# A change to a kernel

A Trainium2 kernel in raw Bass. Each change is traced through the code before it is run; then its result is given, and at the end why.

## The inputs

From the reference program:

~~~python
D_MODEL = 1024
BATCH = 1
SEQ = 1024
DEPTH = 2
DEC_BATCH = 8
DEC_SEQ = 8
PAST_LEN = 1024
PAGE_SIZE = 128
RWKV_HEAD = 64
RWKV_HEADS = D_MODEL // RWKV_HEAD
DECAY_LORA = 64
ICL_LORA = 64
GN_EPS = 64e-5
ATT_HEAD_DIM = 64
ATT_HEADS = D_MODEL // ATT_HEAD_DIM
ATT_KV_HEADS = 4
ATT_GROUP = ATT_HEADS // ATT_KV_HEADS
WINDOW = 128
BLOCK = WINDOW
ATT_SCALE = ATT_HEAD_DIM ** -0.5
NEG = -1e30
N_A = (DEPTH + 1) // 2
N_B = DEPTH // 2
ALPHA = (2 * DEPTH) ** 0.25
BETA = (8 * DEPTH) ** -0.25
LN_EPS = 1e-5
kernel_name = 'rwkv7_swa_sink_alibi_deepnorm_step'
_drawn_inputs = setup_inputs
def setup_inputs(seed: int = 0) -> dict:
    key = jax.random.key(seed)
    ks = jax.random.split(key, 26)
    f32 = jnp.float32
    D, H, N = D_MODEL, RWKV_HEADS, RWKV_HEAD
    HQ, HKV = ATT_HEADS * ATT_HEAD_DIM, ATT_KV_HEADS * ATT_HEAD_DIM
    wb = min(WINDOW, PAST_LEN)
    nrm = lambda k, shape, s: s * jax.random.normal(k, shape, f32)
    att_cols = jnp.concatenate([jnp.ones((HQ + HKV,), f32), jnp.full((HKV,), BETA, f32), jnp.ones((HQ,), f32)])
    return {
        'x_prompt': nrm(ks[0], (BATCH, SEQ, D), 1.0),
        'x_sample': nrm(ks[1], (DEC_BATCH, DEC_SEQ, D), 1.0),
        'state_wkv': nrm(ks[2], (N_A, DEC_BATCH, H, N, N), 0.3),
        'state_shift': nrm(ks[3], (N_A, DEC_BATCH, D), 1.0),
        'cache_win_k': nrm(ks[4], (N_B, DEC_BATCH, wb, ATT_KV_HEADS, ATT_HEAD_DIM), 1.0),
        'cache_win_v': nrm(ks[5], (N_B, DEC_BATCH, wb, ATT_KV_HEADS, ATT_HEAD_DIM), 1.0),
        'ln_g': 1.0 + nrm(ks[6], (DEPTH, D), 0.05),
        'ln_b': nrm(ks[7], (DEPTH, D), 0.02),
        'rwkv_mu': jax.random.uniform(ks[8], (N_A, 6, D), f32),
        'rwkv_w_in': nrm(ks[9], (N_A, 4, D, D), D ** -0.5) * jnp.array([1.0, 1.0, BETA, 1.0], f32)[None, :, None, None],
        'rwkv_w0': jax.random.uniform(ks[10], (N_A, D), f32, -6.0, 1.0),
        'rwkv_w1': nrm(ks[11], (N_A, D, DECAY_LORA), D ** -0.5),
        'rwkv_w2': nrm(ks[12], (N_A, DECAY_LORA, D), 0.5 * DECAY_LORA ** -0.5),
        'rwkv_a0': nrm(ks[13], (N_A, D), 0.3),
        'rwkv_a1': nrm(ks[14], (N_A, D, ICL_LORA), D ** -0.5),
        'rwkv_a2': nrm(ks[15], (N_A, ICL_LORA, D), 0.5 * ICL_LORA ** -0.5),
        'rwkv_k_k': 0.85 + nrm(ks[16], (N_A, D), 0.05),
        'rwkv_k_a': 1.0 + nrm(ks[17], (N_A, D), 0.05),
        'rwkv_r_k': nrm(ks[18], (N_A, H, N), 0.1),
        'rwkv_gn_g': 1.0 + nrm(ks[19], (N_A, D), 0.05),
        'rwkv_gn_b': nrm(ks[20], (N_A, D), 0.02),
        'rwkv_w_out': nrm(ks[21], (N_A, D, D), BETA * D ** -0.5),
        'att_w_in': nrm(ks[22], (N_B, D, 2 * HQ + 2 * HKV), D ** -0.5) * att_cols,
        'att_sinks': nrm(ks[23], (N_B, ATT_HEADS), 1.0),
        'att_w_out': nrm(ks[24], (N_B, HQ, D), BETA * HQ ** -0.5),
    }
def setup_inputs(seed=0):
    import zlib
    import numpy as np
    out = dict(_drawn_inputs(seed))
    spreads = {}
    factors = {'rwkv_r_k': 3.05, 'rwkv_gn_g': 6.909, 'rwkv_gn_b': 26.897, 'att_sinks': 63.059}
    for name, (base, spread) in spreads.items():
        noise = np.random.default_rng([zlib.crc32(name.encode()), seed]).standard_normal(out[name].shape)
        drawn = base * np.exp(spread * noise) if base else spread * noise
        out[name] = __import__('jax').numpy.asarray(drawn.astype(out[name].dtype))
    for name, factor in factors.items():
        out[name] = (out[name] * factor).astype(out[name].dtype)
    return out
~~~

## The kernel

This version passes the check below. Parts that the changes do not touch are left out, as marked.

~~~python
from contextlib import ExitStack
import numpy as np
import concourse.bass as bass
from concourse import mybir
F32 = mybir.dt.float32
F32R = mybir.dt.float32r
ALU = mybir.AluOpType
ACT = mybir.ActivationFunctionType
AX = mybir.AxisListType.X
D = 1024
DT = D // 128
SEQ, NB, NT = 1024, 8, 8
N = SEQ + NB * NT
TILES = SEQ // 128
H, HD = 16, 64
C = 64
KVH, G = 4, 4
# ... lines 18 to 26 left out
class Tensors:
# ... lines 28 to 39 left out
    def sb(self, name, *shape, dtype=F32):
        return self.stack.enter_context(self.nc.sbuf_tensor(f"{self.stage}_{name}", list(shape), dtype))
    def ps(self, name, *shape):
        return self.stack.enter_context(self.nc.psum_tensor(f"{self.stage}_{name}", list(shape), F32))
    def sem(self, name):
        self.sems.append(self.nc.alloc_semaphore(f"{self.stage}_{name}"))
        return self.sems[-1]
# ... lines 47 to 52 left out
HALF_K = N // 4
def mixed_projections(nc, group, a, scr, keep, outp):
    with Tensors(nc, "mix", group) as m:
        mu, rest_mu, w0, a0 = m.sb("mu", 128, 6, DT), m.sb("rest_mu", 128, 6, DT), m.sb("w0", 128, DT), m.sb("a0", 128, DT)
        k_k, k_a, r_k = m.sb("k_k", 128, DT), m.sb("k_a", 128, DT), m.sb("r_k", 128, DT)
        headsum, headpick, ident, tiny = m.sb("headsum", 128, 128), m.sb("headpick", 128, 2), m.sb("ident", 128, 128), m.sb("tiny", 128, 1)
# ... lines 59 to 61 left out
        high, low = (m.sb(x, 128, DT, N, dtype=F32R) for x in ("high", "low"))
# ... lines 63 to 78 left out
        scaled, mixed, rounded, split, freed = (m.sem(x) for x in ("scaled", "mixed", "rounded", "split", "freed"))
        w_rounded, w_copied, w_split, acc_made, evacuated = (m.sem(x) for x in ("w_rounded", "w_copied", "w_split", "acc_made", "evacuated"))
        v_turned, v_kept, hid_acc, hid_made = (m.sem(x) for x in ("v_turned", "v_kept", "hid_acc", "hid_made"))
# ... lines 82 to 88 left out
        V, R, K, G_ = range(4)
# ... lines 90 to 94 left out
        VEC = 8
# ... lines 96 to 189 left out
            def _(pool):
                for j in range(DT):
                    pool.wait_ge(decayed, 3 * j + 1)
                    prompt, sample = both(decay[:, j % 2, 1])
                    pool.memset(prompt.rearrange("p (c t) -> p c t", t=C)[:, :, 0:1], 1.0).then_inc(ones_set, 1)
                    pool.memset(sample[:, :, 0:1], 1.0).then_inc(ones_set, 1)
            @block.tensor
            def _(pe):
                def turn_values(n):
                    s = n % 2
                    if n == 0:
                        pe.wait_ge(small_loaded, SMALLS)
                    pe.wait_ge(evacuated, 3 * n + 3)
                    for k in range(2):
                        for t in range(4):
                            cols = slice(512 * k + 128 * t, 512 * k + 128 * t + 128)
                            mm = pe.transpose(acc[:, s, k, 128 * t:128 * t + 128], out[:, s, cols], ident[:])
                        mm.then_inc(v_turned, 1)
                    pe.transpose(acc[0:64, s, 2, 0:128], out[:, s, SEQ:N], ident[:]).then_inc(v_turned, 1)
# ... lines 209 to 581 left out
def delta_rule(nc, group, a, scr, keep, outp, ahead):
    with Tensors(nc, "delta", group) as m:
        kr, bk = m.sb("kr", 128, 4, 2, DT, 64), m.sb("bk", 128, 2, 2, DT, 64)
        grams = m.sb("grams", 128, 3, DT, 4, 64)
        v_rows = m.sb("v_rows", 128, 3, DT, 64)
        rows, end_diag = m.sb("rows", 128, 2, 2, DT, 64), m.sb("end_diag", 128, DT, 64)
# ... lines 588 to 596 left out
        gate, gated = m.sb("gate", 128, 2, DT, 64), m.sb("gated", 128, 2, DT, 64)
# ... lines 598 to 600 left out
        block_ones, ident, unit64 = m.sb("block_ones", 128, 128), m.sb("ident", 128, 128), m.sb("unit64", 128, 64)
# ... lines 602 to 612 left out
        v_loaded, gate_loaded = [m.sem(f"v_loaded{k}") for k in range(3)], [m.sem(f"gate_loaded{k}") for k in range(2)]
        y_stored, s_loaded, s_stored = [m.sem(f"y_stored{k}") for k in range(2)], m.sem("s_loaded"), m.sem("s_stored")
        gram_made, gram_kept, small_made, coeff_made, picked, spread = (m.sem(x) for x in (
            "gram_made", "gram_kept", "small_made", "coeff_made", "picked", "spread"))
# ... lines 617 to 622 left out
        bonus_made, y_made, normed, y_squared, y_rooted, y_turned, y_gated = (m.sem(x) for x in (
            "bonus_made", "y_made", "normed", "y_squared", "y_rooted", "y_turned", "y_gated"))
# ... lines 625 to 627 left out
        SAMPLE = 2 * TILES
        NORM, SOLVE = 7, 15
# ... lines 630 to 642 left out
        with nc.Block() as block:
# ... lines 644 to 760 left out
            def _(pe):
# ... lines 762 to 782 left out
                def turn_rows(c, k):
# ... lines 784 to 789 left out
                    slot = c % 2 if c < SAMPLE else (c + 1) % 2
# ... lines 791 to 960 left out
            def _(act):
# ... lines 962 to 1031 left out
            def _(dve):
# ... lines 1033 to 1047 left out
                def solve_blocks(c):
                    at = SOLVE * c
                    dve.wait_ge(spread, c + 1)
                    blocks = lm_bank[1][:, :].rearrange("p (u j n) -> p u j n", u=8, j=8)
# ... lines 1052 to 1060 left out
                    src = solved[:].rearrange("p u (o n) -> p u o n", o=1).broadcast_to([128, 8, 8, 8])
                    sel = block_mask[:, :].rearrange("p (u b n) -> p u b n", u=1, n=1).broadcast_to([128, 8, 8, 8])
                    dve.tensor_tensor(inv[:, c % 2, 1].rearrange("p u (b n) -> p u b n", b=8), src, sel, ALU.mult).then_inc(solved_wide, 1)
                def add_grown(c, lev):
                    for g in range(2):
# ... lines 1066 to 1068 left out
                        src = grown_bank[g][:, :].rearrange("p (k j n) -> p k j n", k=2, j=4)[:, k]
# ... lines 1070 to 1076 left out
                def centre_y(c):
                    at, y_in = NORM * c, wide_bank[:, :].rearrange("p (j n) -> p j n", j=DT)
# ... lines 1079 to 1084 left out
                def sum_squares(c):
                    at = NORM * c
                    dve.wait_ge(y_squared, c + 1)
                    dve.tensor_reduce(stat[:, 1], y2[:], AX, ALU.add).then_inc(normed, 1)
                def scale_y(c):
                    at, y = NORM * c, wide_bank[:, :].rearrange("p (j n) -> p j n", j=DT)
# ... lines 1091 to 1153 left out
ROW_TILES = TILES + 1
# ... lines 1155 to 1158 left out
def project_and_norm(nc, group, a, stage, weights, layer, x, parts, w, w_raw, w_raw_loaded, lines, y_tiles, x_rows, o, store, follow):
    with Tensors(nc, stage, group) as m:
        high, low = parts
        work, gain, shift, ident = lines["work"], lines["gain"], lines["shift"], lines["ident"]
        sums, less_mean, squares, root, scale = (m.sb(x, 128, ROW_TILES) for x in ("sums", "less_mean", "squares", "root", "scale"))
        eps = m.sb("eps", 128, 1)
        acc = [m.ps(f"acc{k}", 128, 512) for k in range(4)]
        turn = [m.ps(f"turn{k}", 128, 512) for k in range(4)]
# ... lines 1167 to 1170 left out
        acc_made, added, summed, centred, squared, rooted, inverted, gained, normed = (m.sem(x) for x in (
            "acc_made", "added", "summed", "centred", "squared", "rooted", "inverted", "gained", "normed"))
        turned, high_kept, low_kept, stored = (m.sem(x) for x in ("turned", "high_kept", "low_kept", "stored"))
        with nc.Block() as block:
            @block.sync
            def _(sp):
                def load_y(t):
                    if t >= 2:
                        sp.wait_ge(r_low, t - 1)
                    n = 128 if t < TILES else NB * NT
                    sp.dma_start(work[:, t % 2].rearrange("p (d n) -> p d n", d=DT)[:, :, 0:n], y_tiles[t, :, :, 0:n]).then_inc(y_loaded[t % 2], 16)
                def load_x(k):
                    half, part = k // 3, k % 3
                    cols = slice(HALF * half, HALF * half + HALF)
                    tiles = 3 if part < 2 else 2
                    src = x_rows[384 * part:384 * part + 128 * tiles, cols].rearrange("(t p) c -> p t c", p=128)
                    sp.dma_start(x[:, 3 * part:3 * part + tiles, cols], src).then_inc(x_loaded[k], 16)
                    if part == 2:
                        sp.dma_start(x[:, TILES, cols], x_rows[N - 128:N, cols]).then_inc(x_loaded[k], 16)
                if y_tiles is not None:
                    load_y(0)
                    load_y(1)
                    for k, t in enumerate((2, 5, 8)):
                        load_x(k)
                        for later in range(t, min(t + 3, ROW_TILES)):
                            load_y(later)
                        if k == 0:
                            sp.wait_ge(w_low, DT)
                            sp.dma_start(w_raw[:], weights[1]).then_inc(w_raw_loaded, 16)
                    for k in range(3, 6):
                        load_x(k)
                else:
                    sp.wait_ge(w_low, DT)
                    sp.dma_start(w_raw[:], weights[1]).then_inc(w_raw_loaded, 16)
                for dst, src in ((gain, a["ln_g"][layer]), (shift, a["ln_b"][layer]), (ident, a["ident"])):
                    sp.dma_start(dst[:], src).then_inc(lines_loaded, 16)
                if follow is not None:
                    sp.wait_ge(acc_made, ROW_TILES)
                    follow["load_first"](sp)
                    sp.wait_ge(acc_made, 2 * ROW_TILES)
                    sp.wait_ge(normed, ROW_TILES)
                    follow["sync"](sp)
                if store is not None:
                    for t in range(ROW_TILES):
                        sp.wait_ge(normed, t + 1)
                        store(sp, t, stored)
                    sp.wait_ge(stored, 16 * ROW_TILES)
            @block.gpsimd
            def _(pool):
                pool.memset(eps[:], LN_EPS).then_inc(eps_set, 1)
                if follow is not None:
                    follow["pool"](pool)
            @block.tensor
            def _(pe):
                def project(half, t):
                    n = ROW_TILES * half + t
                    if half == 0:
                        pe.wait_ge(r_high, t + 1)
                    if n >= 4:
                        pe.wait_ge(added, n - 3)
                    for k, (part, weight) in enumerate(((high, 0), (low, 0), (high, 1))):
                        if half == 0 and k == 1:
                            pe.wait_ge(r_low, t + 1)
                        for d in range(DT):
                            if t == 0 and k == 0:
                                pe.wait_ge(w_high, DT * half + d + 1)
                            if t == 0 and k == 2:
                                pe.wait_ge(w_low, DT * half + d + 1)
                            mm = pe.matmul(acc[n % 4][:], part[:, d, standing(t)], w[half][weight][:, d, :], start=k == 0 and d == 0, stop=k == 2 and d == DT - 1)
                    mm.then_inc(acc_made, 1)
                def turn_rows(t):
                    pe.wait_ge(normed, t + 1)
                    for g in range(2):
                        if t >= 2:
                            pe.wait_ge(low_kept, 2 * (t - 2) + g + 1)
                        for j in range(4):
                            d = 4 * g + j
                            mm = pe.transpose(turn[2 * (t % 2) + g][:, 128 * j:128 * j + 128], x[:, t, 128 * d:128 * d + 128], ident[:])
                        mm.then_inc(turned, 1)
                for t in range(ROW_TILES):
                    project(0, t)
                for t in range(ROW_TILES):
                    project(1, t)
                    if follow is not None and t >= 2:
                        if t == 2:
                            pe.wait_ge(lines_loaded, 48)
                        turn_rows(t - 2)
                if follow is not None:
                    banks = (acc[2], acc[0], acc[1]), (acc[3], turn[2], turn[3])
                    def between(k):
                        if k < 2:
                            turn_rows(TILES - 1 + k)
                    def ready(k):
                        pe.wait_ge(added, 2 * ROW_TILES)
                        pe.wait_ge(low_kept, (6, 12, 18)[k])
                    follow["tensor"](pe, banks, turn[0:2], ready, between)
            @block.scalar
            def _(act):
# ... lines 1269 to 1272 left out
                def round_tokens(t):
                    if y_tiles is not None:
                        act.wait_ge(y_loaded[t % 2], 16 * (t // 2 + 1))
                        n = 128 if t < TILES else NB * NT
                        src = work[:, t % 2].rearrange("p (d n) -> p d n", d=DT)[:, :, 0:n]
                    else:
                        src = o[:, :, fresh(t)]
# ... lines 1280 to 1291 left out
                def keep_high(t):
                    if t == TILES - 1:
                        act.wait_ge(acc_made, 2 * ROW_TILES)
                    for g in range(2):
                        act.wait_ge(turned, 2 * t + g + 1)
                        src = turn[2 * (t % 2) + g][:, :].rearrange("p (j n) -> p j n", j=4)
# ... lines 1298 to 1320 left out
            def _(dve):
# ... lines 1322 to 1325 left out
                def rest_of_tokens(t):
                    dve.wait_ge(r_high, t + 1)
                    if y_tiles is not None:
                        n = 128 if t < TILES else NB * NT
                        src = work[:, t % 2].rearrange("p (d n) -> p d n", d=DT)[:, :, 0:n]
                    else:
                        src = o[:, :, fresh(t)]
# ... lines 1333 to 1347 left out
                def scale_row(t):
                    dve.wait_ge(rooted, t + 1)
                    dve.reciprocal(scale[:, t:t + 1], root[:, t:t + 1]).then_inc(inverted, 1)
                    dve.wait_ge(inverted, t + 1)
                    dve.wait_ge(gained, t + 1)
                    dve.scalar_tensor_tensor(x[:, t, :], work[:, 0], scale[:, t:t + 1], shift[:], ALU.mult, ALU.add).then_inc(normed, 1)
                def keep_low(t):
                    for g in range(2):
                        dve.wait_ge(high_kept, 2 * t + g + 1)
                        src = turn[2 * (t % 2) + g][:, :].rearrange("p (j n) -> p j n", j=4)
# ... lines 1358 to 1383 left out
def attention_projections(nc, group, a, scr, tables, parts, wt, weights, out, sample):
# ... lines 1385 to 1387 left out
    w_loaded, stored = ([m.sem(f"{x}{i}") for i in range(2)] for x in ("loaded", "stored"))
# ... lines 1389 to 1396 left out
    def sync(sp):
        for name in ("bias", "sink"):
            sp.dma_start(tables[name][:], a[name]).then_inc(tables["loaded"], 16)
# ... lines 1400 to 1427 left out
    def tensor(pe, banks, spare, ready, between):
        def products(s, k):
            n0, n = PARTS[k]
            three_passes(pe, banks[s][k][:, 0:n], w_high[:, s], w_low[:, s], r_high, r_low, slice(n0, n0 + n)).then_inc(acc_made, 1)
# ... lines 1432 to 1451 left out
    def scalar(act, banks, spare):
        def body(name, i, job, s, first):
            if not first:
                act.wait_ge(stored[s], 32 * i)
            for k, (n0, n) in enumerate(PARTS):
                act.wait_ge(acc_made, 3 * (job + s) + k + 1)
                act.activation(out[:, s, n0:n0 + n], banks[s][k][:, 0:n], ACT.Silu if name == "ag" else ACT.Copy).then_inc(evacuated, 1)
# ... lines 1459 to 1477 left out
def sample_attention(nc, group, a, scr, outp, ident, room, more_room, columns, o_sample):
    m = Tensors(nc, "smp", group)
    k_all, v_all, wide, bias, q_half = room
    score, prob_t, v_rows, k_new, v_new = more_room
    sink, top, low, sums, extra, recip = columns
    caches_loaded, new_loaded, zeroed, widened, stored = (m.sem(x) for x in ("caches_loaded", "new_loaded", "zeroed", "widened", "stored"))
    v_turned, v_kept, scored, biased, vec, raised, p_turned, p_kept, mixed, o_kept = (m.sem(x) for x in (
# ... lines 1485 to 1493 left out
        for half in range(2):
# ... lines 1495 to 1499 left out
    def store(sp):
# ... lines 1501 to 1506 left out
        sp.wait_ge(v_kept, 1)
        for b in range(NB):
            sp.dma_start(outp["v_sample"][WIN - NT:WIN, b, :], v_rows[NT * b:NT * b + NT, :]).then_inc(stored, 16)
        sp.wait_ge(stored, 16 * (5 + NB))
    def pool(pool):
        pool.wait_ge(caches_loaded, 16 * len(caches))
        pool.memset(wide[:], 0.0).then_inc(zeroed, 1)
        pool.wait_ge(zeroed, 1)
        pool.wait_ge(new_loaded, 16 * NEW_LOADS)
        for n in range(KVH):
            p = slice(64 * (n % 2), 64 * (n % 2) + 64)
            for b in range(NB):
                pool.tensor_copy(wide[p, n // 2, b, 32 * n:32 * n + 32].rearrange("p (g t) -> p g t", g=G),
                                 q_half[p, G * n:G * n + G, NT * b:NT * b + NT]).then_inc(widened, 1)
    def tensor(pe, job, k, banks):
        def score_sequence(b):
            if b < 2:
                pe.wait_ge(v_kept, 1)
# ... lines 1525 to 1531 left out
        def turn_probs(b):
            if b >= 4:
                pe.wait_ge(p_kept, b // 2 - 1)
            at = 256 * (b % 2)
            pe.transpose(banks[b // 2 % 2][:, at:at + 128], score[:, b, 0:WIN], ident[:])
            mm = pe.transpose(banks[b // 2 % 2][0:NEW, at + 128:at + 256], score[:, b, WIN:WIN + NEW], ident[:])
            if b % 2:
                mm.then_inc(p_turned, 1)
        def values(j):
            pe.wait_ge(p_kept, NB // 2)
            if j:
                pe.wait_ge(o_kept, NB)
            for b in range(NB):
                o = banks[b // 4][:, 128 * (b % 4):128 * (b % 4) + 128]
                pe.matmul(o, v_all[:, b, 128 * j:128 * j + 128], prob_t[:, b, 0, :], start=True, stop=False)
                mm = pe.matmul(o, v_rows[0:NEW, 128 * j:128 * j + 128], prob_t[0:NEW, b, 1, :], start=False, stop=True)
            mm.then_inc(mixed, 1)
        if (job, k) == (2, 0):
            pe.wait_ge(new_loaded, 16 * NEW_LOADS)
            for j in range(2):
                mm = pe.transpose(banks[0][0:NEW, 128 * j:128 * j + 128], v_new[:, j, :], ident[:])
            mm.then_inc(v_turned, 1)
        if job == 3 or (job, k) == (4, 0):
            if (job, k) == (3, 0):
                pe.wait_ge(caches_loaded, 16 * len(caches))
                pe.wait_ge(widened, KVH * NB)
# ... lines 1558 to 1564 left out
        if job == 7 and k != 1:
            values(k // 2)
    def scalar(act, job, banks):
        if job == 2:
            act.wait_ge(v_turned, 1)
            act.activation(v_rows[0:NEW], banks[0][0:NEW, 0:256], ACT.Copy).then_inc(v_kept, 1)
        if job == 4:
            act.wait_ge(vec, 2)
            for b in range(NB):
                act.activation(score[:, b, :], score[:, b, :], ACT.Exp, bias=low[:, b:b + 1], accum_out=sums[:, b:b + 1]).then_inc(raised, 1)
            act.activation(extra[:], low[:], ACT.Exp, bias=sink[:]).then_inc(raised, 1)
        if job == 5:
            for c in range(NB // 2):
                act.wait_ge(p_turned, c + 1)
                bank = banks[c % 2]
                act.activation(prob_t[:, 2 * c:2 * c + 2, 0, :], bank[:, :].rearrange("p (b s n) -> p b s n", b=2, s=2)[:, :, 0, :], ACT.Copy)
                act.activation(prob_t[0:NEW, 2 * c:2 * c + 2, 1, :], bank[0:NEW, :].rearrange("p (b s n) -> p b s n", b=2, s=2)[:, :, 1, :], ACT.Copy).then_inc(p_kept, 1)
    def vector(dve, job, banks):
        if job == 4:
            dve.wait_ge(caches_loaded, 16 * len(caches))
            for b in range(NB):
                dve.wait_ge(scored, b + 1)
                dve.tensor_tensor_reduce(score[:, b, :], banks[b % 2][:, 0:WIN + NEW], bias[:, b, :], SCALE, -1e30,
                                         ALU.add, ALU.max, top[:, b:b + 1]).then_inc(biased, 1)
            dve.wait_ge(biased, NB)
            dve.tensor_scalar(low[:], top[:], sink[:], None, ALU.max).then_inc(vec, 1)
            dve.wait_ge(vec, 1)
            dve.tensor_scalar(low[:], low[:], -1.0, None, ALU.mult).then_inc(vec, 1)
        if job == 5:
            dve.wait_ge(raised, NB + 1)
            dve.tensor_tensor(sums[:], sums[:], extra[:], ALU.add).then_inc(vec, 1)
            dve.wait_ge(vec, 3)
            dve.reciprocal(recip[:], sums[:]).then_inc(vec, 1)
            dve.wait_ge(vec, 4)
            scale = recip[:, :].rearrange("p (b o) -> p b o", o=1).broadcast_to([128, NB, WIN + NEW])
            dve.tensor_tensor(score[:], score[:], scale, ALU.mult).then_inc(vec, 1)
        if job == 7:
            for j in range(2):
                dve.wait_ge(mixed, j + 1)
                for c in range(2):
                    for n in (2 * j, 2 * j + 1):
                        src = banks[c][64 * (n % 2):64 * (n % 2) + 64, :].rearrange("p (b r) -> p b r", b=4)[:, :, 32 * n:32 * n + 32]
                        src = src.rearrange("p b (i h t) -> p i h b t", i=2, h=2)
                        for h in range(2):
                            dst = o_sample[64 * h:64 * h + 64, 2 * n:2 * n + 2, 32 * c:32 * c + 32].rearrange("p i (b t) -> p i b t", b=4)
                            dve.tensor_copy(dst, src[:, :, h]).then_inc(o_kept, 1)
    return {"load_caches": load_caches, "load_new": load_new, "store": store, "pool": pool, "tensor": tensor, "scalar": scalar, "vector": vector}
# ... lines 1612 to 1634 stand in the diff
            return (t,) if t == 0 else (t - 1, t)
# ... lines 1636 to 1641 stand in the diff
                def load_keys(block, place, done):
                    for e in range(2):
                        for h in range(2):
                            dst = keys[64 * h:64 * h + 64, :, 128 * place:128 * place + 128].rearrange("p (i e) k -> p i e k", e=2)
                            sp.dma_start(dst[:, :, e, :], scr["ak"][block, 64 * e:64 * e + 64, :, :]).then_inc(done, 16)
                for t in range(TILES):
# ... lines 1648 to 1661 stand in the diff
                        ahead(sp)
                sp.dma_start(outp["k_prompt"], scr["ak"][TILES - 1]).then_inc(copied, 16)
                sp.dma_start(outp["v_prompt"], scr["av"][TILES - 1]).then_inc(copied, 16)
                sp.wait_ge(copied, 32)
# ... lines 1666 to 1688 stand in the diff
                    for i in range(2):
                        for h in range(2):
                            p = slice(64 * h, 64 * h + 64)
                            mm = pe.matmul(sc[:, g % 2, h, 256 * i:256 * i + width(t)], q_in[p, t % 2, 2 * g + i, :],
# ... lines 1693 to 1739 stand in the diff
                    for g in range(KVH):
                        if t:
# ... lines 1742 to 1751 stand in the diff
            @block.vector
            def _(dve):
                dve.wait_ge(small_loaded, 32)
                def bias_group(t, g):
                    dve.wait_ge(scored, 4 * t + g + 1)
                    for i in range(2):
                        for h in range(2):
                            head = 4 * g + 2 * i + h
                            table = bias[:, head, 2 - len(blocks(t)):2]
                            src = sc[:, g % 2, h, 256 * i:256 * i + width(t)].rearrange("p (s n) -> p s n", n=128)
                            dve.tensor_tensor_reduce(score[:, t % 2, head, 0:width(t)].rearrange("p (s n) -> p s n", n=128), src, table,
# ... lines 1763 to 1805 stand in the diff
    "gn_g": (128, DT, 64), "gn_b": (128, DT, 64), "s_sample": (128, DT, NB, 64), "w_out": (2, 128, DT, HALF),
    "ln_g": (2, 128, D), "ln_b": (2, 128, D), "x_rows": (N, D), "w_att": (20, 128, DT, 128), "w_att_out": (2, 128, DT, HALF),
    "sink": (128, H), "sink_sample": (128, 1), "k_cache": (128, NB, 2, WIN), "v_cache": (128, NB, 256),
}
_OUTS = {
    "y": (N, D), "wkv_prompt": (128, DT, 64), "wkv_sample": (128, DT, NB, 64), "shift": (NB + 1, D),
    "k_prompt": (128, 2, 128), "v_prompt": (128, 2, 128), "k_sample": (128, NB, 2, WIN), "v_sample": (WIN, NB, 256),
}
def constants():
    r = np.arange(128)
    head, tok = r // 64, r % 64
    same = head[:, None] == head[None, :]
    before, upto = tok[:, None] < tok[None, :], tok[:, None] <= tok[None, :]
    seq = tok[:, None] // NT == tok[None, :] // NT
    gram = np.stack([np.stack([sign * (m & part)[:, 0:64] for sign, m in ((-1.0, before), (-1.0, upto), (1.0, before), (1.0, upto))], 1)
                     for part in (np.ones_like(seq), seq)], 1)
    col = np.arange(64)
    levels = np.stack([(tok[:, None] // (2 * b) == col // (2 * b)) & (tok[:, None] // b % 2 == 0) & (col // b % 2 == 1) for b in (8, 16, 32)], 1)
    slopes = 2.0 ** (-8.0 * np.arange(1, H + 1) / H)
    dead = -1e31
    q, k = r[:, None], r[None, :]
    far, own = q - k + 128, q - k
# ... lines 1828 to 1842 left out
    return {k: np.ascontiguousarray(v, dtype=np.float32) for k, v in {
        "reset": np.broadcast_to(reset, (128, N)), "headsum": same, "headpick": head[:, None] == np.arange(2),
        "gram_mask": gram, "same_block": tok[:, None] // 8 == col // 8, "unit64": tok[:, None] == col, "block_mask": tok[:, None] // 8 == np.arange(8), "row_pick": r[:, None] % 8 == np.arange(8),
        "unit8": r[:, None] % 8 == np.arange(8), "level_mask": levels, "block_ones": r[:, None] // 8 == r // 8,
        "ident": np.eye(128), "tiny": np.full((128, 1), 1e-37), "seq_mask": tok[:, None] // NT == np.arange(NB),
        "bias": bias, "bias_sample": bias_s,
    }.items()}
def program(nc, a, outp):
    scr = {}
    for name, tiles in (("g", DT), ("y", DT), ("aq", DT), ("ak", 2), ("av", 2), ("ag", DT)):
        scr[name] = nc.dram_tensor(f"scr_{name}", (TILES + 1, 128, tiles, 128), F32, kind="Internal").ap()
    for name in ("r", "xg"):
        scr[name] = nc.dram_tensor(f"scr_{name}", (DT, 128, N), F32, kind="Internal").ap()
    for name in ("kr", "bk"):
        scr[name] = nc.dram_tensor(f"scr_{name}", (TILES + 1, 128, 2, DT, 128), F32, kind="Internal").ap()
    scr["vt"] = nc.dram_tensor("scr_vt", (2 * TILES + 1, 128, DT, 64), F32, kind="Internal").ap()
    with Tensors(nc, "all") as m:
        keep = {"bonus": m.sb("bonus", 128, 2 * TILES + 1, DT), "ends": m.sb("ends", 128, DT, SEQ // C),
                "ends_sample": m.sb("ends_sample", 128, DT, NB)}
        mixed_projections(nc, None, a, scr, keep, outp)
        with Tensors(nc, "sample_rows", m) as t:
            more_room = (t.sb("score", 128, NB, WIN + NEW), t.sb("prob_t", 128, NB, 2, 128), t.sb("v_rows", 128, 256),
# ... lines 1865 to 1867 left out
        delta_rule(nc, None, a, scr, keep, outp, lambda sp: sp.dma_start(w_raw[:], a["w_out"][0]).then_inc(w_out_loaded, 16))
        x, ident = m.sb("x", 128, ROW_TILES, D), m.sb("ident", 128, 128)
        tables = {"loaded": m.sem("tables_loaded"), "sink": m.sb("sink", 128, H), "ident": ident}
        def halves_of_weights(t, half):
            return tuple(t.sb(f"w{half}_{x}", 128, DT, HALF, dtype=F32R) for x in ("high", "low"))
        with Tensors(nc, "one", m) as t:
            second = halves_of_weights(t, 1)
        with Tensors(nc, "two", m) as t:
            low_of_o = t.sb("low", 128, DT, N, dtype=F32R)
        with Tensors(nc, "sample", m) as t:
            room = (t.sb("k_all", 128, NB, 2, WIN), t.sb("v_all", 128, NB, 256), t.sb("wide", 128, 2, NB, 128),
                    t.sb("bias", 128, NB, WIN + NEW), t.sb("q_half", 128, H, NEW))
# ... lines 1880 to 1948 left out
    got = {k: r[f"out_{k}"] for k in _OUTS}
# ... lines 1950 to 1958 left out
~~~

## The check

Each version is built for the chip and then run in the instruction-level simulator with its race detector on. The run must end, and the outputs must be finite and agree with the reference within bounds. A version can fail by a data race, a semaphore race, a deadlock, NaN or inf, wrong values, a read of memory that it has not written, or a refusal by the build. The simulator fills memory that was never written with NaN and refuses most reads of bytes that still belong to an earlier tile.

## Change 1, to the kernel above

~~~diff
--- before.py
+++ after.py
@@ -1612,23 +1612,25 @@
 def attention(nc, group, a, scr, outp, o, tables, o_sample, ahead):
     with Tensors(nc, "att", group) as m:
         q_in, keys = m.sb("q_in", 128, 2, DT, 128), m.sb("keys", 128, KVH, 4 * 128)
-        v_in, gate = m.sb("v_in", 128, 2, 2, 128), m.sb("gate", 128, 2, DT, 128)
-        v_rows = m.sb("v_rows", 128, 2, 256)
+        v_in, gate = m.sb("v_in", 128, TILES, 2, 128), m.sb("gate", 128, 2, DT, 128)
+        v_rows = m.sb("v_rows", 128, TILES, 256)
         bias, sink, ident, small_loaded = (tables[x] for x in ("bias", "sink", "ident", "loaded"))
         score = m.sb("score", 128, 2, H, 256)
         prob_t = m.sb("prob_t", 128, KVH, 2, 512)
         gate_sample = m.sb("gate_sample", 128, DT, NB * NT)
-        top, low, sums, extra = (m.sb(x, 128, H) for x in ("top", "low", "sums", "extra"))
+        top, low, extra = (m.sb(x, 128, H) for x in ("top", "low", "extra"))
+        sums = m.sb("sums", 128, 2, H)
         sc = m.ps("sc", 128, 2, 2, 512)
         turn = m.ps("turn", 128, 2, 512)
         pv = m.ps("pv", 128, 2, 512)
         loaded = [m.sem(f"loaded{i}") for i in range(2)]
         keys_loaded = [m.sem(f"keys_loaded{i}") for i in range(2)]
         gate_loaded = [m.sem(f"gate_loaded{i}") for i in range(2)]
-        v_turned, v_kept = m.sem("v_turned"), m.sem("v_kept")
+        v_loaded, v_turned, v_kept = m.sem("v_loaded"), m.sem("v_turned"), m.sem("v_kept")
         scored, biased, topped, lowered, sunk = (m.sem(x) for x in ("scored", "biased", "topped", "lowered", "sunk"))
-        raised, totalled, inverted, normed = (m.sem(x) for x in ("raised", "totalled", "inverted", "normed"))
-        p_turned, p_kept, mixed, gated = (m.sem(x) for x in ("p_turned", "p_kept", "mixed", "gated"))
+        raised, totalled, inverted = (m.sem(x) for x in ("raised", "totalled", "inverted"))
+        spread, gate_scaled = m.sem("spread"), m.sem("gate_scaled")
+        p_turned, p_kept, p_kept_too, mixed, gated = (m.sem(x) for x in ("p_turned", "p_kept", "p_kept_too", "mixed", "gated"))
         copied, own_loaded = m.sem("copied"), m.sem("own_loaded")
         own_gated = m.sem("own_gated")
         def blocks(t):
@@ -1636,6 +1638,19 @@
         def width(t):
             return 128 * len(blocks(t))
         PLACE = (0, 1, 2, 3, 1, 2, 3, 1)
+        USES = [("values", k) for k in range(TILES // 2)]
+        for tile in range(TILES):
+            for group4 in range(KVH):
+                if group4 % 2 == 0:
+                    USES.append(("sums", tile, group4 // 2))
+                USES += [("probs", tile, group4, part) for part in range(len(blocks(tile)))]
+        PROBS = [use for use in USES if use[0] == "probs"]
+        def by_vector(b, g, s):
+            return g % 2 == 1 and s == 1
+        PROBS_ACT = [use for use in PROBS if not by_vector(*use[1:])]
+        PROBS_DVE = [use for use in PROBS if by_vector(*use[1:])]
+        def turn_bank(*use):
+            return turn[:, USES.index(use) % 2, :]
         with nc.Block() as block:
             @block.sync
             def _(sp):
@@ -1648,14 +1663,14 @@
                     slot = t % 2
                     if t >= 2:
                         sp.wait_ge(scored, 4 * (t - 1))
-                        sp.wait_ge(v_turned, t - 1)
                     sp.dma_start(q_in[:, slot], scr["aq"][t]).then_inc(loaded[slot], 16)
                     if t and PLACE[t] <= PLACE[t - 1]:
                         load_keys(t - 1, PLACE[t] - 1, keys_loaded[t % 2])
                     load_keys(t, PLACE[t], keys_loaded[t % 2])
-                    sp.dma_start(v_in[:, slot], scr["av"][t]).then_inc(loaded[slot], 16)
+                    if t == 0:
+                        sp.dma_start(v_in[:], scr["av"][0:TILES].rearrange("t p j n -> p t j n")).then_inc(v_loaded, 16)
                     if t >= 2:
-                        sp.wait_ge(gated, 8 * (t - 1))
+                        sp.wait_ge(gated, 2 * (t - 1))
                     sp.dma_start(gate[:, slot], scr["ag"][t]).then_inc(gate_loaded[slot], 16)
                     if t == 1:
                         sp.dma_start(gate_sample[:], scr["ag"][TILES, :, :, 0:NB * NT]).then_inc(own_loaded, 16)
@@ -1663,26 +1678,44 @@
                 sp.dma_start(outp["k_prompt"], scr["ak"][TILES - 1]).then_inc(copied, 16)
                 sp.dma_start(outp["v_prompt"], scr["av"][TILES - 1]).then_inc(copied, 16)
                 sp.wait_ge(copied, 32)
-            @block.gpsimd
-            def _(pool):
-                for t in range(TILES):
-                    for g in range(KVH):
-                        pool.wait_ge(inverted, 4 * t + g + 1)
-                        for h in range(4 * g, 4 * g + 4):
-                            pool.tensor_scalar(score[:, t % 2, h, 0:width(t)], score[:, t % 2, h, 0:width(t)], sums[:, h:h + 1], None, ALU.mult).then_inc(normed, 1)
             @block.tensor
             def _(pe):
                 pe.wait_ge(small_loaded, 32)
+                def wait_for_bank(*use):
+                    n = USES.index(use) - 2
+                    if n < 0:
+                        return
+                    last = USES[n]
+                    if last[0] == "values":
+                        pe.wait_ge(v_kept, last[1] + 1)
+                    elif last[0] == "sums":
+                        pe.wait_ge(gate_scaled, 2 * last[1] + last[2] + 1)
+                    elif by_vector(*last[1:]):
+                        pe.wait_ge(p_kept_too, PROBS_DVE.index(last) + 1)
+                    else:
+                        pe.wait_ge(p_kept, PROBS_ACT.index(last) + 1)
+                def turn_values(k):
+                    wait_for_bank("values", k)
+                    for t in range(2):
+                        for j in range(2):
+                            at = 256 * t + 128 * j
+                            mm = pe.transpose(turn_bank("values", k)[:, at:at + 128], v_in[:, 2 * k + t, j, :], ident[:])
+                    mm.then_inc(v_turned, 1)
+                def spread_sums(b, i):
+                    pe.wait_ge(inverted, 4 * b + 2 * i + 2)
+                    wait_for_bank("sums", b, i)
+                    for j in range(4):
+                        head = 8 * i + 2 * j
+                        rows = sums[:, b % 2, head:head + 2].rearrange("p (h o) -> p h o", o=1).broadcast_to([128, 2, 64])
+                        mm = pe.matmul(turn_bank("sums", b, i)[:, 128 * j:128 * j + 128], rows, ident[:], start=True, stop=True)
+                    mm.then_inc(spread, 1)
                 def turn_probs(b, g):
-                    pe.wait_ge(normed, 16 * b + 4 * g + 4)
-                    if b or g:
-                        pe.wait_ge(p_kept, 4 * b + g)
-                    if g == 0:
-                        pe.wait_ge(v_kept, b + 1)
+                    pe.wait_ge(raised, 20 * b + 5 * g + 5)
                     for s in range(len(blocks(b))):
+                        wait_for_bank("probs", b, g, s)
                         for h in range(4):
-                            mm = pe.transpose(turn[:, s, 128 * h:128 * h + 128], score[:, b % 2, 4 * g + h, 128 * s:128 * s + 128], ident[:])
-                    mm.then_inc(p_turned, 1)
+                            mm = pe.transpose(turn_bank("probs", b, g, s)[:, 128 * h:128 * h + 128], score[:, b % 2, 4 * g + h, 128 * s:128 * s + 128], ident[:])
+                        mm.then_inc(p_turned, 1)
                 def scores(t, g):
                     if t or g >= 2:
                         pe.wait_ge(biased, 16 * t + 4 * (g - 1))
@@ -1693,47 +1726,60 @@
                                            keys[p, g, 128 * (PLACE[t] + 1) - width(t):128 * (PLACE[t] + 1)], start=True, stop=True)
                     mm.then_inc(scored, 1)
                 def values(b, i):
-                    pe.wait_ge(p_kept, 4 * b + 2 * i + 2)
+                    pe.wait_ge(p_kept, 1 + max(PROBS_ACT.index(use) for use in PROBS_ACT if use[1:3] == (b, 2 * i + 1)))
                     if b:
-                        pe.wait_ge(gated, 8 * (b - 1) + 4 * i + 4)
-                    for s, k in enumerate(blocks(b)):
-                        for e in range(2):
-                            g = 2 * i + e
-                            mm = pe.matmul(pv[64 * e:64 * e + 64, i, :], v_rows[:, k % 2, 64 * g:64 * g + 64], prob_t[:, g, s, :],
-                                           start=s == 0, stop=k == b)
+                        pe.wait_ge(p_kept_too, 2 * (b - 1) + i + 1)
+                        pe.wait_ge(gated, 2 * (b - 1) + i + 1)
+                    else:
+                        pe.wait_ge(v_kept, TILES // 2)
+                    for g in (2 * i, 2 * i + 1):
+                        for s, k in enumerate(blocks(b)):
+                            probs = prob_t[:, g, s, :].rearrange("p (j h n) -> p h j n", j=2, h=2)
+                            for h in range(2):
+                                at = 256 * (g % 2)
+                                mm = pe.matmul(pv[64 * h:64 * h + 64, i, at:at + 256], v_rows[:, k, 64 * g:64 * g + 64], probs[:, h], start=s == 0, stop=k == b)
                     mm.then_inc(mixed, 1)
                 for t in range(TILES):
-                    pe.wait_ge(loaded[t % 2], 32 * (t // 2 + 1))
+                    pe.wait_ge(loaded[t % 2], 16 * (t // 2 + 1))
                     pe.wait_ge(keys_loaded[t % 2], 64 * sum(2 if u and PLACE[u] <= PLACE[u - 1] else 1 for u in range(t % 2, t + 1, 2)))
                     for g in range(KVH):
+                        if t and g % 2 == 0:
+                            spread_sums(t - 1, g // 2)
                         if t:
                             turn_probs(t - 1, g)
+                        if t >= 2 and g == 0:
+                            values(t - 2, 1)
+                        if t and g == 2:
+                            values(t - 1, 0)
                         scores(t, g)
-                        if t and g % 2:
-                            values(t - 1, g // 2)
-                    if t:
-                        pe.wait_ge(p_kept, 4 * t)
-                    for j in range(2):
-                        mm = pe.transpose(turn[:, 0, 128 * j:128 * j + 128], v_in[:, t % 2, j, :], ident[:])
-                    mm.then_inc(v_turned, 1)
+                    if t == 0:
+                        pe.wait_ge(v_loaded, 16)
+                        for k in range(TILES // 2):
+                            turn_values(k)
                 for g in range(KVH):
+                    if g % 2 == 0:
+                        spread_sums(TILES - 1, g // 2)
                     turn_probs(TILES - 1, g)
+                    if g == 0:
+                        values(TILES - 2, 1)
                     if g % 2:
                         values(TILES - 1, g // 2)
             @block.scalar
             def _(act):
                 def keep_probs(b, g):
-                    act.wait_ge(p_turned, 4 * b + g + 1)
-                    if b:
-                        act.wait_ge(mixed, 2 * (b - 1) + g // 2 + 1)
                     for s in range(len(blocks(b))):
-                        keep = act.activation(prob_t[:, g, s, :], turn[:, s, :], ACT.Copy)
-                    keep.then_inc(p_kept, 1)
+                        if not by_vector(b, g, s):
+                            act.wait_ge(p_turned, PROBS.index(("probs", b, g, s)) + 1)
+                            if b:
+                                act.wait_ge(mixed, 2 * (b - 1) + g // 2 + 1)
+                            act.activation(prob_t[:, g, s, :], turn_bank("probs", b, g, s), ACT.Copy).then_inc(p_kept, 1)
                 def raise_group(t, g):
                     act.wait_ge(lowered, 4 * t + g + 1)
+                    if t >= 2:
+                        act.wait_ge(spread, 2 * (t - 1))
                     for h in range(4 * g, 4 * g + 4):
                         act.activation(score[:, t % 2, h, 0:width(t)], score[:, t % 2, h, 0:width(t)], ACT.Exp, bias=low[:, h:h + 1],
-                                       accum_out=sums[:, h:h + 1]).then_inc(raised, 1)
+                                       accum_out=sums[:, t % 2, h:h + 1]).then_inc(raised, 1)
                     act.wait_ge(sunk, 4 * t + g + 1)
                     act.activation(extra[:, 4 * g:4 * g + 4], extra[:, 4 * g:4 * g + 4], ACT.Exp).then_inc(raised, 1)
                 for t in range(TILES):
@@ -1742,10 +1788,10 @@
                             keep_probs(t - 1, g)
                         if g:
                             raise_group(t, g - 1)
-                    act.wait_ge(v_turned, t + 1)
-                    if t >= 2:
-                        act.wait_ge(mixed, 2 * (t - 1))
-                    act.activation(v_rows[:, t % 2, :], turn[:, 0, 0:256], ACT.Copy).then_inc(v_kept, 1)
+                    if t == 0:
+                        for k in range(TILES // 2):
+                            act.wait_ge(v_turned, k + 1)
+                            act.activation(v_rows[:, 2 * k:2 * k + 2, :].rearrange("p t n -> p (t n)"), turn_bank("values", k), ACT.Copy).then_inc(v_kept, 1)
                     raise_group(t, KVH - 1)
                 for g in range(KVH):
                     keep_probs(TILES - 1, g)
@@ -1763,43 +1809,62 @@
                                                      SCALE, -1e30, ALU.add, ALU.max, top[:, head:head + 1]).then_inc(biased, 1)
                     hs = slice(4 * g, 4 * g + 4)
                     dve.wait_ge(biased, 16 * t + 4 * g + 4)
-                    if t:
-                        dve.wait_ge(normed, 16 * (t - 1) + 4 * g + 4)
                     dve.tensor_tensor(low[:, hs], top[:, hs], sink[:, hs], ALU.max).then_inc(topped, 1)
                     dve.wait_ge(topped, 4 * t + g + 1)
                     dve.tensor_scalar(low[:, hs], low[:, hs], -1.0, None, ALU.mult).then_inc(lowered, 1)
                     dve.wait_ge(lowered, 4 * t + g + 1)
+                    if t:
+                        dve.wait_ge(totalled, 4 * (t - 1) + g + 1)
                     dve.tensor_tensor(extra[:, hs], low[:, hs], sink[:, hs], ALU.add).then_inc(sunk, 1)
                 def norm_group(t, g):
-                    hs = slice(4 * g, 4 * g + 4)
+                    total = sums[:, t % 2, 4 * g:4 * g + 4]
                     dve.wait_ge(raised, 20 * t + 5 * g + 5)
-                    dve.tensor_tensor(sums[:, hs], sums[:, hs], extra[:, hs], ALU.add).then_inc(totalled, 1)
+                    dve.tensor_tensor(total, total, extra[:, 4 * g:4 * g + 4], ALU.add).then_inc(totalled, 1)
                     dve.wait_ge(totalled, 4 * t + g + 1)
-                    dve.reciprocal(sums[:, hs], sums[:, hs]).then_inc(inverted, 1)
-                def gate_group(b, g):
-                    if g == 0:
+                    dve.reciprocal(total, total).then_inc(inverted, 1)
+                def keep_probs(b, g):
+                    dve.wait_ge(p_turned, PROBS.index(("probs", b, g, 1)) + 1)
+                    dve.wait_ge(mixed, 2 * (b - 1) + g // 2 + 1)
+                    dve.tensor_copy(prob_t[:, g, 1, :], turn_bank("probs", b, g, 1)).then_inc(p_kept_too, 1)
+                def scale_gate(b, i):
+                    if i == 0:
                         dve.wait_ge(gate_loaded[b % 2], 16 * (b // 2 + 1))
-                    dve.wait_ge(mixed, 2 * b + g // 2 + 1)
-                    for h in range(2):
-                        p = slice(64 * h, 64 * h + 64)
-                        src = pv[64 * (g % 2):64 * (g % 2) + 64, g // 2, :].rearrange("p (j h n) -> p j h n", j=2, h=2)[:, :, h, :]
-                        dve.tensor_tensor(o[p, 2 * g:2 * g + 2, 128 * b:128 * b + 128], src, gate[p, b % 2, 2 * g:2 * g + 2, :], ALU.mult).then_inc(gated, 1)
+                    dve.wait_ge(spread, 2 * b + i + 1)
+                    half = gate[:, b % 2, 4 * i:4 * i + 4, :]
+                    dve.tensor_tensor(half, half, turn_bank("sums", b, i).rearrange("p (j n) -> p j n", j=4), ALU.mult).then_inc(gate_scaled, 1)
+                def gate_half(b, i):
+                    dve.wait_ge(mixed, 2 * b + i + 1)
+                    dve.wait_ge(gate_scaled, 2 * b + i + 1)
+                    dve.tensor_tensor(o[:, 4 * i:4 * i + 4, 128 * b:128 * b + 128], pv[:, i, :].rearrange("p (j n) -> p j n", j=4),
+                                      gate[:, b % 2, 4 * i:4 * i + 4, :], ALU.mult).then_inc(gated, 1)
                 for t in range(TILES):
                     if t >= 2:
-                        dve.wait_ge(p_turned, 4 * (t - 1))
+                        dve.wait_ge(p_turned, 8 * (t - 2) + 4)
                     for g in range(KVH):
+                        if t and g % 2 == 0:
+                            scale_gate(t - 1, g // 2)
+                        if t >= 2 and g % 2:
+                            keep_probs(t - 1, g)
                         bias_group(t, g)
                         if g:
                             norm_group(t, g - 1)
-                        if t and g % 2:
-                            gate_group(t - 1, g - 1)
-                            gate_group(t - 1, g)
+                        if t >= 2 and g == 0:
+                            gate_half(t - 2, 1)
+                        if t and g == 2:
+                            gate_half(t - 1, 0)
                     norm_group(t, KVH - 1)
                     if t == 1:
                         dve.wait_ge(own_loaded, 16)
                         dve.tensor_tensor(o[:, :, SEQ:N], o_sample[:], gate_sample[:], ALU.mult).then_inc(own_gated, 1)
                 for g in range(KVH):
-                    gate_group(TILES - 1, g)
+                    if g % 2 == 0:
+                        scale_gate(TILES - 1, g // 2)
+                    else:
+                        keep_probs(TILES - 1, g)
+                    if g == 0:
+                        gate_half(TILES - 2, 1)
+                    if g % 2:
+                        gate_half(TILES - 1, g // 2)
 _INS = {
     "xpad": (128, DT, XPAD), "mu": (128, 6, DT), "w0": (128, DT), "a0": (128, DT), "lora1": (128, 2, DT, 64),
     "lora2": (DT, 64, 2, 128), "w_in": (4, DT, 128, DT, 128), "k_k": (128, DT), "k_a": (128, DT), "r_k": (128, DT),
~~~

### Trace

1. The hunks in diff order.
- Buffers: `v_in` and `v_rows` grow from 2 slots to TILES=8, and `sums` gets two slots. Semaphores `v_loaded`, `spread`, `gate_scaled`, `p_kept_too` come; `normed` goes.
- `USES`, `PROBS`, `PROBS_ACT`, `PROBS_DVE`, `by_vector`, `turn_bank`: the two banks of `turn` rotate over all uses.
- Sync: one `v_in` DMA; the `v_turned` wait is gone; the gate wait is `gated >= 2*(t-1)`.
- The gpsimd normalisation is removed.
- PE: `wait_for_bank`, `turn_values`, `spread_sums`, `turn_probs` per part, `values` with g outermost and heads split by partition half, delayed.
- ACT: `keep_probs` per part, `raise_group` waits `spread`, four `v_rows` copies.
- DVE: `keep_probs`, `scale_gate`, `gate_half`; the `normed` wait is replaced by `totalled`.

2. Space. `v_in` and `v_rows` each go from 2048 to 8192 bytes per partition and `sums` adds 64, so growth is 12352 bytes. The surrounding stack lies partly in lines left out, so no total can be formed. PSUM stays at 4+2+2 = 8 banks.

3. Does `USES` match PE issue order? Values take 0..3. Tile 0: sums 4, probs 5, 6, sums 7, probs 8, 9. Tile b≥1 starts at 10b: sums, g0s0, g0s1, g1s0, g1s1, sums, g2s0, g2s1, g3s0, g3s1. PE issues `turn_values(0..3)` in round 0, then for t≥1 `spread_sums(t-1, g//2)` on even g before `turn_probs(t-1, g)`. The orders agree, also in the tail.

4. Bank reuse. Use 2 waits `v_kept` 1; use 4 waits `v_kept` 3; use 5 waits 4. Use 7 waits `p_kept` 1; use 9 waits `gate_scaled` 2. Use 10 waits `p_kept` 3, for (0,2,0). Use 12 waits `gate_scaled` 3, for sums(1,0): 2*1+0+1. Use 16 waits for g1s1, `p_kept_too` 1; use 17 waits `gate_scaled` 4. Each awaited number is bumped by the one engine that reads that use, in list order. Each bank is rewritten only after its reader completes, so no collision of the kind the Trainium skill's PSUM page describes arises on `turn`.

5. The `p_turned` counts. It rises once per part: 4 for tile 0, 8 per later tile. DVE at t≥2 waits `8 * (t - 2) + 4`: 4 at t=2, meaning tile 0 complete; 44 at t=7, meaning tiles 0..5 complete. That covers every read of `score[:, t % 2]` before `bias_group` overwrites it. ACT and DVE waits use `PROBS.index(...) + 1`, the same numbering.

6. Does removing the `normed` wait expose `low`? `low[:, hs]` at t is rewritten after `norm_group(t-1, g)`, which waited `raised >= 20(t-1)+5g+5`; all of tile t-1's groups ran before round t. ACT's exponentials reading `low` are therefore complete. ACT had also waited `sunk`, so DVE's own earlier read of `low` is complete. `extra` is rewritten after `totalled >= 4(t-1)+g+1`, the completion of its last reader. Closed.

7. `sums`. ACT writes slot t%2 after `spread >= 2*(t-1)`: at t=2, value 2 means both matmul batches of tile 0. The reader waits `inverted >= 4*b+2*i+2`, covering heads 8i..8i+7. `total` is added, awaited, then inverted. The same-engine read-after-write hazard on the VectorE page is met by the `totalled` wait.

8. Spread layout. The stationary operand is [128,2,64] with step 0 over 64, giving M=128; the moving one is `ident`. Output row m, column n is `sums[n, head + m//64]`. Four outputs of 512 bytes fill one 2048-byte bank, each finished in one matmul, so the later `start=True` clears bits but no data. Tile 4i+j holds heads 8i+2j and 8i+2j+1, and `gate` holds them on the same partition halves. SBUF reads with a repeated step lie along the partition, with dim 0 intact. The product matches the gate.

9. Values layout. `prob_t` columns are head-in-group 2j+h times 128 tokens; `probs[:, h]` is [128,2,128]. It lands in `pv[64h:64h+64, i, 256*(g%2)+128j+n]`, which is tile 4i+2(g%2)+j in `gate_half`. The score head is `4 * g + 2 * i + h` with partition half h, in agreement. `v_rows[:, 2k+t]` is filled from `v_in[:, 2k+t, j]` at 256t+128j, the former column order. Output and moving operand each have 256 elements per partition.

10. Can a start clear an open accumulation? For g=2i, s=0 starts h=0 (quadrants 0,1) and h=1 (quadrants 2,3); s=1 adds to both. Only then does g=2i+1 start. The PSUM page makes zero regions bank × quadrant, so open groups are disjoint and closed groups only lose bits. Data stays.

11. Guards of `values(b,i)`. `p_kept` reaches the last ACT use for group 2i+1, its s=0, which covers group 2i too. s=1 of the odd group is covered by `p_kept_too >= 2(b-1)+i+1`. `gated >= 2(b-1)+i+1` is `gate_half(b-1,i)`, the last read of that `pv` bank. Tile 0 waits `v_kept` 4. Conversely both `keep_probs` wait `mixed >= 2(b-1)+g//2+1`. PE orders values (0,0),(0,1),(1,0),..., so that number names `values(b-1,g//2)`.

12. Gate. `scale_gate(b,0)` waits `gate_loaded`; the in-place product raises `gate_scaled`, awaited by `gate_half`. The load for t waits `gated >= 2(t-1)`, i.e. `gate_half(t-2,1)`. `scale_gate` takes one PSUM and one SBUF input, legal for VectorE. The load for t=1 uses slot 1, first use.

13. Deadlock, round t=2. PE `spread_sums(1,0)` needs `inverted` 6 and `p_kept` 3, both from earlier rounds. `turn_probs(1,0)` part 1 needs `gate_scaled` 3; DVE starts the round with that after `p_turned` 4 and `spread` 3. `values(0,1)` needs `p_kept` 4, then `scores(2,0)`. DVE does `bias_group(2,0)` and `gate_half(0,1)`, giving `gated` 2, which frees the gate load; `q_in` was issued before that wait. At g=1 ACT keeps g0s0 and g0s1, freeing g1s0 and g1s1; DVE keeps g1s1, then biases. `norm_group(2,0)` needs ACT's raise after its g1 keep only. At g=2 `spread_sums(1,1)` needs g1s0; part 0 needs `p_kept_too` 1; part 1 needs `gate_scaled` 4, issued by DVE before `bias_group(2,2)`. `values(1,0)` needs `gated` 1, from round 1. At g=3 both turn parts need ACT keeps of g2, whose `mixed` 2 is `values(0,1)`, done. No cycle.

14. Edges. Round 1: DVE runs no `keep_probs`, since t≥2 is required and tile 0 has one part; the scaling of tile 0 needs `v_kept` 3 and 4, raised at the end of ACT's round 0. Round 7 repeats round 2 with b=6. Tail: `scale_gate(7,0)`, `gate_half(6,1)`, `keep_probs(7,1)`, `gate_half(7,0)`, `scale_gate(7,1)`, `keep_probs(7,3)`, `gate_half(7,1)` mirror PE's `values(6,1)`, `values(7,0)`, `values(7,1)`.

15. Sync. `loaded[slot]` now rises 16 per tile and PE waits `16 * (t // 2 + 1)`. The next DMA on the same semaphore is issued after `scored >= 4(t-1)`, so the counts cannot mix and `q_in` is free. `v_in` is loaded once, awaited by `v_loaded` 16, never overwritten. Its DRAM source keeps partitions outermost, with 512-byte or longer runs. The ordering of the earlier `av` stores lies in lines left out.

16. Numbers. Unnormalised exponentials are at most 1, because `low` is minus the maximum of score and sink. The total includes the sink term, so it is at least about 1. Scaling the gate by its reciprocal equals the former normalisation algebraically.

17. Weighing. No fault found. The remaining doubts are the unseen SBUF total and builder acceptance of a step-0 stationary operand. The riskiest new access is the rotated `turn` bank with mixed ACT/DVE readers, closed by `wait_for_bank`, especially `pe.wait_ge(p_kept_too, PROBS_DVE.index(last) + 1)`. The forecast is a pass.

Verdict before the run: it passes the check (chance of passing: 86 in 100).

### Result

The version was refused by the build.

~~~text
AssertionError: matmul: the stationary operand (lhsT) lowers to [[32, 128], [1, 2], [0, 64]], which must be a [K, M] pattern with exactly one free dimension (got 3 dims including the partition dim); slice or rearrange lhsT so its free dims merge (the compiler back end: "RHS AP can only have one free dimension")
  line 1960, in program: attention(nc, m, a, scr, outp, o, tables, o_sample,
  line 1681, in attention: @block.tensor
  line 1747, in _: spread_sums(t - 1, g // 2)
  line 1710, in spread_sums: mm = pe.matmul(turn_bank("sums", b, i)[:, 128 * j:128 * j + 128], rows, ident[:], start=True, stop=True)
~~~

## Trying a fix

The build refuses the first matmul in `spread_sums`, reached by `spread_sums(t - 1, g // 2)`. Its stationary operand `rows` takes two neighbouring columns of `sums` and repeats each 64 times. The lowered pattern has partition step 32, from 2 * 16 elements of `sums`, then [1, 2] for the heads and [0, 64] for the repeats. Steps 1 and 0 cannot merge, while only one free dimension is allowed. The change's `broadcast_to([128, 2, 64])` set this off. A repair can spread one head per matmul: one column repeated 64 times gives only [0, 64], and its output goes to partitions 64*h to 64*h+63. This needs no new buffer, copy or wait. The other printed stationary operand of the change, `v_rows[:, k, 64 * g:64 * g + 64]`, is one contiguous run.

~~~diff
--- before.py
+++ after.py
@@ -1706,7 +1706,8 @@
                     wait_for_bank("sums", b, i)
                     for j in range(4):
-                        head = 8 * i + 2 * j
-                        rows = sums[:, b % 2, head:head + 2].rearrange("p (h o) -> p h o", o=1).broadcast_to([128, 2, 64])
-                        mm = pe.matmul(turn_bank("sums", b, i)[:, 128 * j:128 * j + 128], rows, ident[:], start=True, stop=True)
+                        for h in range(2):
+                            head = 8 * i + 2 * j + h
+                            rows = sums[:, b % 2, head:head + 1].broadcast_to([128, 64])
+                            mm = pe.matmul(turn_bank("sums", b, i)[64 * h:64 * h + 64, 128 * j:128 * j + 128], rows, ident[:], start=True, stop=True)
                     mm.then_inc(spread, 1)
                 def turn_probs(b, g):
~~~

Each stationary operand now has one free dimension of 64, and the two outputs fill the same 128 rows as before. `spread` still rises once, on the last matmul, and bank guards keep their counts. No space is added. Remaining risks are a refusal of step 0 itself, and the three-dimensional moving operand in `values`, which the build had not reached when it stopped. A pass is likely. Chance of passing: 80 in 100.

The patched version passed the check.

The pass confirms that the build takes one 64-fold repeated column as `rows`, and that the moving operand of `values` is accepted; the patched version was not run on a chip. The patch cures the fault and gives up only the pairing of two heads in one matmul: eight calls replace four per `spread_sums`. "The other printed stationary operand" omits the transposes' inputs from `v_in` and `score`; each is one run.

## Why change 1 failed

A stationary operand must be a [K, M] pattern with a single free dimension; the rule comes from the builder's message. Two pairs merge only where one [step, count] gives the same walk, and the walk a,a,...,b,b,... has none. Before the change no matmul read `sums`: Pool's `tensor_scalar` took `sums[:, h:h + 1]` as a per-partition scalar, so the rule did not come into play.

On a chip. The build refuses this version, so no program exists and nothing reaches a chip.

The trace in hindsight. Step 8 is the wrong one. It wrote the operand as "[128,2,64] with step 0 over 64, giving M=128" and accepted it because "SBUF reads with a repeated step lie along the partition, with dim 0 intact". That tests only the partition rule; how many free dimensions a stationary operand may have was assumed. The contrast with `v_rows[:, k, 64 * g:64 * g + 64]`, one free run, should have prompted the question. Step 17 named the step-0 stationary operand as a doubt but ranked it below `wait_for_bank` and gave 86. The patched version passed with a step of 0 still in the operand, so the repeat itself was not the obstacle.

Step 13 says that at g=1 ACT keeps g0s0 and g0s1. The kernel prints ACT's `for g in range(KVH):` and `if t:` above `keep_probs(t - 1, g)`, so ACT keeps those two parts in its g=0 trip, and its g=1 trip keeps g1s0. Taken as ACT's own trip, the step places them one trip late, which does not harm its finding of no cycle.

To carry over. When a change feeds a broadcast or rearranged pattern to a matmul as `lhsT`, lower it to [step, count] pairs and check that the free dimensions merge into exactly one; a step-1 dimension followed by a step-0 one, each with a count above 1, does not.
